# A change to a kernel

A Trainium2 kernel in Tile. Each change is traced through the code before it is run; then its result is given, and at the end why.

## The inputs

From the reference program:

~~~python
D_MODEL = 1024
BATCH = 1
SEQ = 1024
DEPTH = 1
HEAD_DIM = 64
A_HEADS = 8
A_Q_RANK = 256
A_V_LATENT = 128
IDX_HEADS = 8
IDX_DIM = 64
B_HEADS = 8
D_FF = 2816
MAX_TOPK = 256
Q_BLOCK = 128
ROPE_THETA = 10000.0
EPS = 1e-6
A_WIDTH = A_HEADS * HEAD_DIM
B_WIDTH = B_HEADS * HEAD_DIM
IN_SPLITS = (A_Q_RANK, HEAD_DIM, A_V_LATENT, IDX_DIM, IDX_HEADS,
             B_WIDTH, B_WIDTH, B_WIDTH, D_MODEL, D_MODEL)
IN_COLS = sum(IN_SPLITS)
kernel_name = 'hybrid_dsa_stickbreak_macaron'
_drawn_inputs = setup_inputs
def setup_inputs(seed: int = 0) -> dict:
    key = jax.random.key(seed)
    ks = jax.random.split(key, 24)
    f32 = jnp.float32
    def w(k, shape, fan_in):
        return jax.random.normal(k, shape, f32) * (fan_in ** -0.5)
    def gain(k, shape):
        return 1.0 + 0.02 * jax.random.normal(k, shape, f32)
    L = DEPTH
    return {
        'x': jax.random.normal(ks[0], (BATCH, SEQ, D_MODEL), f32),
        'positions': jnp.broadcast_to(jnp.arange(SEQ, dtype=jnp.int32), (BATCH, SEQ)),
        'g_ffn1': gain(ks[1], (L, D_MODEL)),
        'w1_gate': w(ks[2], (L, D_MODEL, D_FF), D_MODEL),
        'w1_up': w(ks[3], (L, D_MODEL, D_FF), D_MODEL),
        'w1_down': w(ks[4], (L, D_FF, D_MODEL), D_FF),
        'g_mix': gain(ks[5], (L, D_MODEL)),
        'w_in': w(ks[6], (L, D_MODEL, IN_COLS), D_MODEL),
        'g_cq': gain(ks[7], (L, A_Q_RANK)),
        'w_uq_a': w(ks[8], (L, A_Q_RANK, A_WIDTH), A_Q_RANK),
        'w_q_idx': w(ks[9], (L, A_Q_RANK, IDX_HEADS * IDX_DIM), A_Q_RANK),
        'g_q_a': gain(ks[10], (L, HEAD_DIM)),
        'g_k_a': gain(ks[11], (L, HEAD_DIM)),
        'w_uv_a': w(ks[12], (L, A_HEADS, A_V_LATENT, HEAD_DIM), A_V_LATENT),
        'w_o_a': w(ks[13], (L, A_WIDTH, D_MODEL), A_WIDTH),
        'w_o_b': w(ks[14], (L, B_WIDTH, D_MODEL), B_WIDTH),
        'w_out': w(ks[15], (L, D_MODEL, D_MODEL), D_MODEL),
        'g_ffn2': gain(ks[16], (L, D_MODEL)),
        'w2_gate': w(ks[17], (L, D_MODEL, D_FF), D_MODEL),
        'w2_up': w(ks[18], (L, D_MODEL, D_FF), D_MODEL),
        'w2_down': w(ks[19], (L, D_FF, D_MODEL), D_FF),
    }
def setup_inputs(seed=0):
    import zlib
    import numpy as np
    out = dict(_drawn_inputs(seed))
    spreads = {}
    factors = {'g_ffn1': 5.455, 'g_mix': 5.095, 'g_cq': 8.0, 'g_q_a': 8.0, 'g_k_a': 8.0, 'g_ffn2': 7.616}
    for name, (base, spread) in spreads.items():
        noise = np.random.default_rng([zlib.crc32(name.encode()), seed]).standard_normal(out[name].shape)
        drawn = base * np.exp(spread * noise) if base else spread * noise
        out[name] = __import__('jax').numpy.asarray(drawn.astype(out[name].dtype))
    for name, factor in factors.items():
        out[name] = (out[name] * factor).astype(out[name].dtype)
    return out
~~~

## The kernel

This version passes the check below. Parts that the changes do not touch are left out, as marked.

~~~python
from contextlib import ExitStack
from collections import defaultdict
from math import prod
import random
import concourse.bass as bass
import concourse.tile as tile
from concourse import mybir
from concourse._compat import with_exitstack
from concourse.masks import make_identity
F32 = mybir.dt.float32
F32R = mybir.dt.float32r
I32 = mybir.dt.int32
# ... lines 13 to 19 left out
PSUM = bass.MemoryType.PSUM
DRAM = bass.MemoryType.DRAM
PE, DVE, ACT, POOL, SP = "PE", "DVE", "Activation", "Pool", "SP"
P = 128
S = 1024
D = 1024
NT = S // P
ND = D // P
DFF = 2816
NF = DFF // P
H = 8
HD = 64
QR = 256
# ... lines 33 to 38 left out
C_CQ, C_KA, C_QB, C_KB, C_VB, C_GA, C_GB = 0, 256, 520, 1032, 1544, 2056, 3080
# ... lines 40 to 57 left out
    def __init__(self, weave, tiles, tag, bufs, shape=(P, 512), dt=F32):
        self.weave, self.tiles, self.tag, self.bufs, self.shape, self.dt, self.live = weave, tiles, tag, bufs, list(shape), dt, []
# ... lines 60 to 67 left out
        w.held[t.tensor.name] = holds
        self.live = (self.live + [t])[-self.bufs:]
# ... lines 70 to 73 left out
class Weave:
    HOP = 0.15
    def __init__(self, nc):
# ... lines 77 to 79 left out
        self.by, self.held, self.marks = {}, defaultdict(int), {}
        self.streams, self.own, self.last = [], None, 0.0
# ... lines 82 to 104 left out
        by = self.by.get(name)
        return 0.0 if by == eng else 0.35 if by == PE else self.HOP
    def flush(self):
        traced = self.nc.cur_bb.bb.instructions
        for i in traced[self.seen:]:
            eng = str(i.engine).split(".")[-1]
# ... lines 111 to 123 left out
            else:
# ... lines 125 to 132 left out
                if not any(a.space == PSUM for a in outs + ins) and (max(a.free_size() for a in outs + ins) > H or eng == DVE and len(reads) > 1):
                    pace = 0.5 if len(reads) < 2 else 0.1
                    if eng == POOL:
                        self.shared = self.shared[-3:] + [(t, t + cost)]
                        self.free[DVE] += (1 - pace) * min(cost, max(self.sbuf - t, 0.0))
                    if eng == DVE:
                        for a, z in self.shared:
                            cost += max(min((z - max(a, t)), (t + cost - max(a, t)) / pace), 0.0) * (1 - pace)
                        self.sbuf = t + cost
                t += cost
                self.free[eng] = self.last = t
# ... lines 144 to 170 left out
        return t
    def spawn(self, gen, rank=1, own=None):
        s = Stream(gen, rank, own or self.own)
        self.streams.append(s)
        self.step(s)
        return s
    def step(self, s):
        own, self.own = self.own, s.own
        try:
            s.need = next(s.gen)
            if not isinstance(s.need, tuple):
                s.need = s.need,
        except StopIteration:
            self.flush()
            s.end = self.last + self.HOP
            self.streams.remove(s)
        self.own = own
    def run(self, own):
        while any(s.own == own for s in self.streams):
            self.flush()
            best = None
            for s in self.streams:
                eng, *needs = s.need
                ready = max(self.when(needs, eng), s.since)
                if ready < float("inf"):
                    rank = next((n for n in needs if isinstance(n, int)), s.rank if eng == PE else min(s.rank, 1))
                    slack = next((n for n in needs if isinstance(n, float)), 0.0)
                    key = max(ready, self.free[eng] if eng != SP else 0.0), rank, ready + slack
                    if best is None or key < best[0]:
                        best = key, s
            assert best, [(s.gen.__name__, s.need) for s in self.streams]
            best[1].since = best[0][0]
            self.step(best[1])
@with_exitstack
def trunk(ctx, tc, x, positions, g_ffn1, w1_gate, w1_up, w1_down, g_mix, w_in, g_cq, w_uq_a, w_q_idx,
          g_q_a, g_k_a, w_uv_a, w_o_a, w_o_b, w_out, g_ffn2, w2_gate, w2_up, w2_down, inv_freq, out):
    nc = tc.nc
    cst = ctx.enter_context(tc.tile_pool(name="cst", bufs=1))
    small = ctx.enter_context(tc.tile_pool(name="small", bufs=4))
    dram = ctx.enter_context(tc.tile_pool(name="dram", bufs=1, space=DRAM))
    ctx.enter_context(tc.tile_pool(name="edge", bufs=1, side="right")).tile([P, 8], F32, name="edger")
    outer = ctx.enter_context(tc.tile_pool(name="outer", bufs=1, side="right"))
    def rawt(name):
        return outer.tile([P, 1024], F32, tag="raw", name=name, bufs=2)
    def wt(name):
        return outer.tile([P, 1024], F32R, tag="w", name=name, bufs=4)
    hpool = []
    def ht(name, dt=F32R):
        return hpool[-1].tile([P, 1024], dt, tag="h", name=name, bufs=16)
    def sm(name, n=1, dt=F32, bufs=4):
        return small.tile([P, n], dt, name=name, bufs=bufs)
    cst.tile([P, 24], F32, name="edgel")
    ident = cst.tile([P, P], F32, name="ident")
    make_identity(nc, ident)
    cst.tile([P, 16], F32, name="pad")
    mhalf = cst.tile([P, H], F32, name="mhalf")
    nc.vector.memset(mhalf, -0.5)
    def column(g, n, name):
        t = cst.tile([P, n], F32, name=name)
        nc.sync.dma_start(t, g[0].rearrange("(k p) -> p k", p=P))
        return t
    def rsqrt(ss, n, dim):
        ms = sm("ms", n)
        nc.vector.tensor_scalar(ms, ss, 1.0 / dim, EPS, op0=ALU.mult, op1=ALU.add)
# ... lines 235 to 244 stand in the diff
        nc.gpsimd.tensor_tensor(wl[:, 0:n], raw[:, 0:n], f32(wh[:, 0:n]), op=ALU.subtract)
        return wh, wl
    def kview(k, n):
        return lambda raw: (raw[:, 0:k * n].rearrange("p (k f) -> p k f", k=k), k * n)
    def wcols(w, c0, n, k0, k, nm, **kw):
        return split(w[0, k0 * P:(k0 + k) * P, c0:c0 + n].rearrange("(k p) f -> p k f", p=P), nm, kview(k, n), **kw)
    def mm3(ps, ah, al, bh, bl, first, last):
        nc.tensor.matmul(ps, ah, bh, start=first, stop=False)
        nc.tensor.matmul(ps, ah, bl, start=False, stop=False)
        nc.tensor.matmul(ps, al, bh, start=False, stop=last)
    def chunks(nk):
        first = 512 if nk - 512 >= 256 or nk <= 512 else nk - 256
        return [(c0, min(first, nk) if not c0 else nk - first) for c0 in range(0, nk, first)]
    def in_turn(*sources):
        order = [f for n in range(max(n for f, n in sources)) for f, m in sources if n < m]
        at = [0]
        def tile_(name):
            at[0] += 1
            return order[(at[0] - 1) % len(order)](name)
        return tile_
    def banks(psum, first=None):
        at = [0]
        def bank(name, letter=None):
            if letter is None:
                letter = "abcd"[at[0] % 4]
                at[0] += 1
            return (first if first and letter == "a" else psum).tile([P, 512], F32, tag=letter, name=name, bufs=2)
        return bank
    def normed(xs, nm, place):
        xn = []
        for t, xt in enumerate(xs):
            xnt = place(f"{nm}xn{t}")
            ss = sm("ss")
            nc.scalar.activation(xnt, xt, AF.Square, accum_out=ss)
            rs = rsqrt(ss, 1, D)
            nc.vector.tensor_scalar(xnt, xt, rs, None, op0=ALU.mult)
            xn.append(xnt)
        return xn
    def turned(xn, k, bank):
        ps = bank("pst")
        for j in range(4):
            nc.tensor.transpose(ps[:, j * P:(j + 1) * P], xn[j][:, k * P:(k + 1) * P], ident)
        return ps
    def turned_half(xn, gcol, bank, half, hi, lo, ks=range(ND)):
        cols = slice(half * 512, half * 512 + 512)
        for k in ks:
            ps = turned(xn, k, bank)
            nc.scalar.activation(hi[k][:, cols], ps, AF.Copy, scale=gcol[:, k:k + 1])
            nc.vector.scalar_tensor_tensor(lo[k][:, cols], ps, gcol[:, k:k + 1], f32(hi[k][:, cols]),
                                           op0=ALU.mult, op1=ALU.subtract)
    def parts(nm):
        return [ht(f"{nm}hi{k}") for k in range(ND)], [ht(f"{nm}lo{k}") for k in range(ND)]
    FACTORS = {1: ("A11", "B11"), 2: ("A12", "B21"), 3: ("S4", "B22"), 4: ("A22", "T4"),
               5: ("S1", "T1"), 6: ("S2", "T2"), 7: ("S3", "T3")}
    HI, LO = slice(0, 512), slice(512, 1024)
    def halve(t, src, eng=None):
        nc.scalar.activation(t[:, HI], src, AF.Copy)
        (eng or nc.gpsimd).tensor_tensor(t[:, LO], src, f32(t[:, HI]), op=ALU.subtract)
        return t
    class Right:
        ROWS = {"B11": (0, 0), "B21": (0, 1), "B12": (1, 0), "B22": (1, 1)}
        def __init__(self, g, bank, gains, yt, ct, tt, ts, spare, nm):
            self.g, self.bank, self.gains, self.yt, self.ct = g, bank, gains, yt, ct
            self.tt, self.ts, self.spare, self.nm = tt, ts, spare, nm
# ... lines 309 to 312 left out
        def gain(self, first=0):
            rows = self.gains(f"{self.nm}g")[0:ND, 0:P]
            nc.sync.dma_start(rows, self.g[0].rearrange("(k p) -> k p", p=P))
# ... lines 316 to 318 left out
            nc.tensor.transpose(ps, rows, ident[0:ND, 0:ND])
# ... lines 320 to 331 left out
        def norm(self, t):
            xt = self.x[t]
            for c, out_ in ((slice(0, 1024), xt),) if self.half else ((HI, self.y[0, 0][t]), (LO, self.y[0, 1][t])):
# ... lines 335 to 338 left out
        def turn(self, n, letters="abcd", less=None, between=0, also=None):
            if n not in self.B:
                self.operands(n)
            rows, out = self.y[self.ROWS[n]], []
            for k in range(4):
                ps = self.bank("pst", letters[k % len(letters)])
                for j in range(4):
                    nc.tensor.transpose(ps[:, j * P:(j + 1) * P], rows[j][:, k * P:(k + 1) * P], ident)
# ... lines 347 to 351 left out
                self.keep([(t[:, HI], ps)])
                self.less([t[:, LO]], [ps], [f32(t[:, HI])])
# ... lines 354 to 371 left out
        def kept(self):
            both = [f32(self.ts(f"{self.nm}raw{k}")) for k in range(4)]
            self.raw = {"T1": [t[:, LO] for t in both], "T3": [t[:, HI] for t in both]}
        def kept2(self):
            self.raw["T4"] = [self.ct(f"{self.nm}r21{k}") for k in range(4)]
        def low(self, n, eng):
            if n not in self.B:
                self.operands(n)
            for t, r in zip(self.B[n], self.raw[n]):
                nc.scalar.activation(t[:, HI], r, AF.Copy)
            for t, r in zip(self.B[n], self.raw[n]):
                eng.tensor_tensor(t[:, LO], r, f32(t[:, HI]), op=ALU.subtract)
    def loader(raw, nm):
        def load(w, f, name):
# ... lines 386 to 389 left out
        return load
    def ffn_in(nm, R, wg, wu, raw, op, sums, ct, bank, staged, rows, first=None, beside=lambda n, ins: None):
        B, load = R.B, loader(raw, nm)
        def left_sides(rs, name, pinned, early=False):
            A11, A12, A21, A22 = (r[:, q] for r in rs for q in (HI, LO))
            O = {n: op(f"{name}{n}") for n in ("A11", "S2", "S3", "S1", "A12", "A22", "S4")}
            s1, s2, s3, s4 = (sums(f"{name}s{n}") for n in range(1, 5))
            in_turn_ = tc.keep_in_program_order if pinned else lambda i: i
            if early:
                halve(O["A11"], A11)
            def rest():
# ... lines 401 to 404 left out
                for n, src in (("A11", A11), ("S2", s2), ("S3", s3), ("S1", s1), ("A12", A12), ("A22", A22), ("S4", s4))[early:]:
                    halve(O[n], src)
                return O
            return rest if early else rest()
        def times(a, b, ps, start=True):
            for k in range(4):
                c, l = slice(k * P, (k + 1) * P), slice(512 + k * P, 512 + (k + 1) * P)
                nc.tensor.matmul(ps, a[:, c], b[k][:, HI], start=start and k == 0, stop=False, skip_group_check=True)
                nc.tensor.matmul(ps, a[:, c], b[k][:, LO], start=False, stop=False, skip_group_check=True)
                ins = nc.tensor.matmul(ps, a[:, l], b[k][:, HI], start=False, stop=k == 3, skip_group_check=True)
            return ins
        def mul(O, n, ps, start=True):
            a, b = FACTORS[n]
            beside("1675243".index(str(n)), times(O[a], B[b], ps, start))
        def products(O, name, nxt):
# ... lines 420 to 432 left out
            tc.keep_in_program_order(nc.vector.tensor_add(u3, u3, pd))
# ... lines 434 to 441 left out
        def opening(raws, rows, nxt):
            A = [dict(zip(("A11", "A12", "A21", "A22"), (r[:, q] for r in rs for q in (HI, LO)))) for rs in raws]
# ... lines 444 to 473 left out
            for t, n in enumerate((("A11",), ("A12",), (), ())):
                R.keep(copies[1 + 2 * t:3 + 2 * t], nc.vector)
                if 4 - t <= len(rows):
                    R.stat(rows[t + len(rows) - 4])
# ... lines 478 to 480 left out
            S = {n: sums(f"{nm}s{n}") for n in ("S1", "S2", "S3", "S4")}
            A11, A12, A21, A22 = (A[1][n] for n in ("A11", "A12", "A21", "A22"))
            nc.vector.tensor_add(S["S1"], A21, A22)
            nc.vector.tensor_sub(S["S2"], S["S1"], A11)
            A[1].update(S)
            for t in rows:
# ... lines 487 to 501 left out
            nc.gpsimd.tensor_sub(S["S3"], A11, A21)
            nc.gpsimd.tensor_sub(S["S4"], A12, S["S2"])
            left(1, "S3")
            R.less(r["T2"], R.turn("B22", "bcdc"), r["T1"])
            R.low("T1", nc.gpsimd)
            half(0, 1, 0, "d")
            half(1, 1, 0, "b")
            R.low("T2", nc.vector)
            left(1, "S4", "A22")
            half(0, 1, 1)
            gate(0, 1)
            half(1, 1, 1)
            gate(1, 1)
            R.less(r["T3"], r["T2"], r["T3"])
            pb = bank("pb", "b")
            up(6, pb)
            R.low("T3", nc.vector)
            nc.vector.tensor_add(u2, u2, pb)
            nxt = nxt()
            pd = bank("pd", "d")
            up(5, pd)
            u3 = ct(f"{nm}u3")
            nc.vector.tensor_add(u3, u2, pd)
            R.less(r["T4"], r["T4"], r["T2"])
            pc = bank("pc", "c")
            up(7, pc)
            R.low("T4", nc.vector)
            nc.vector.tensor_mul(sg[0, 0], sg[0, 0], pa)
            nc.vector.tensor_add(u3, u3, pc)
            nxt = nxt()
            up(3, pd, False)
            c12 = ct(f"{nm}c12")
            nc.vector.tensor_add(c12, u2, pd)
            up(4, pc, False)
            nc.vector.tensor_add(u2, u2, pc)
            return [sg[0, 0], sg[0, 1], sg[1, 0], sg[1, 1]], (None, c12, u2, u3), nxt
        def silu(c):
            sg = ct(f"{nm}sg")
            nc.scalar.activation(sg, c[0], AF.Silu)
            for t in c[1:]:
                nc.scalar.activation(t, t, AF.Silu)
            return sg, *c[1:]
        def finish(p, H, S):
            (a11, a21, a12, a22), (s1, s2, s3) = H, S
            nc.vector.tensor_add(s1, a21, a22)
            nc.vector.tensor_sub(s2, s1, a11)
            nc.vector.tensor_sub(s3, a11, a21)
            nc.vector.tensor_sub(a21, a12, s2)
            for n, t in enumerate((a11, a12, a22, s1, s2, s3, a21)):
                nc.sync.dma_start(staged[p][n * P:(n + 1) * P, :], t)
        def lefts(p, e, pinned=False, early=False):
            if p == NF // 2:
                return None
            return left_sides([load((wg, wu)[e], 2 * p + q, f"{nm}{e}r{p}") for q in range(2)], f"{nm}{e}{p}", pinned, early)
        for p in range(NF // 2):
            if not p:
                first = first or [[load(w, q, f"{nm}{e}r0") for q in range(2)] for e, w in enumerate((wg, wu))]
                with tc.manual_schedule(engines={e.engine for e in (nc.tensor, nc.vector, nc.scalar, nc.gpsimd)}):
                    H, u, nxt = opening(first, rows, lambda: lefts(1, 0, early=True))
            else:
                for e, w in enumerate((wg, wu)):
                    u, nxt = products(nxt, f"{nm}{e}", lambda: lefts(p + e, 1 - e, True))
                    if not e:
                        H = silu(u)
            for a, b in zip(H, u):
                if b is not None:
                    nc.vector.tensor_mul(a, a, b)
            finish(p, H, u[1:])
    STAGED = {n: i for i, n in enumerate(("A11", "A12", "A22", "S1", "S2", "S3", "S4"))}
    def ffn_out(nm, xs, wd, raw, op, sums, aux, bank, staged, after):
        A, Bl = slice(0, 512), slice(512, 1024)
        def left(n, p, eng=None):
            src = sums(f"{nm}{n}{p}r")
            nc.sync.dma_start(src, staged[p][STAGED[n] * P:(STAGED[n] + 1) * P, :])
            return halve(op(f"{nm}{n}{p}"), src, eng)
        def rows(f, c=slice(0, 1024)):
            return wd[0, f * P:(f + 1) * P, c]
        def wraw(parts, name):
            t = raw(name)
            at = 0
            for src in parts:
                n = src.shape[-1]
                nc.sync.dma_start(t[:, at:at + n], src)
                at += n
            return t
        def feed(n, p):
            V = nc.vector
            if n == 0:
                w1, w2 = wraw([rows(2 * p)], f"{nm}w1"), wraw([rows(2 * p + 1)], f"{nm}w2")
                t2, t4 = op(f"{nm}T2"), op(f"{nm}T4")
                a, b = sums(f"{nm}t2"), sums(f"{nm}t4")
                V.tensor_sub(a, w1[:, Bl], w1[:, A])
                V.tensor_sub(a, w2[:, Bl], a)
                V.tensor_sub(b, w2[:, A], a)
                return (left("S2", p), halve(t2, a, V)), (left("A22", p, V), halve(t4, b, V))
            if n == 1:
                w1 = wraw([rows(2 * p)], f"{nm}w1")
                t1, b11 = op(f"{nm}T1"), op(f"{nm}B11")
                a = sums(f"{nm}t1")
                V.tensor_sub(a, w1[:, Bl], w1[:, A])
                return (left("S1", p), halve(t1, a, V)), (left("A11", p, V), halve(b11, w1[:, A], V))
            if n == 2:
                w1 = wraw([rows(2 * p, Bl), rows(2 * p + 1, Bl)], f"{nm}w1")
                t3, b22 = op(f"{nm}T3"), op(f"{nm}B22")
                a = sums(f"{nm}t3")
                V.tensor_sub(a, w1[:, Bl], w1[:, A])
                return (left("S3", p), halve(t3, a, V)), (left("S4", p, V), halve(b22, w1[:, Bl], V))
            src = sums(f"{nm}b21")
            nc.sync.dma_start(src, rows(2 * p + 1, A))
            return (left("A12", p), halve(op(f"{nm}B21"), src, V)),
        def onto(x_, ps):
            nc.vector.scalar_tensor_tensor(x_, ps, 0.5, x_, op0=ALU.mult, op1=ALU.add)
        def add(x_, t):
            return lambda: nc.vector.tensor_add(x_, x_, t)
        u2, later = [], []
        for n, ps_ in enumerate(((6, 4), (5, 1), (7, 3), (2,))):
            ps = [[bank(f"p{q}", "abcd"[m]) for m in range(4)] for q in ps_]
            last = NF // 2 - 1
            for p in range(NF // 2):
                for q, (S, T) in enumerate(feed(n, p)):
                    for m in range(4):
                        h, l = slice(m * P, (m + 1) * P), slice(512 + m * P, 512 + (m + 1) * P)
                        nc.tensor.matmul(ps[q][m], S[:, h], T[:, HI], start=p == 0, stop=False)
                        nc.tensor.matmul(ps[q][m], S[:, h], T[:, LO], start=False, stop=False)
                        nc.tensor.matmul(ps[q][m], S[:, l], T[:, HI], start=False, stop=p == last)
                for _ in range(2):
                    if later:
                        tc.keep_in_program_order(later.pop(0)())
                after(n, p)
            half = []
            for m in range(4):
                x11, x12, x21, x22 = (xs[t][:, c] for t in (m, m + 4) for c in (A, Bl))
                if n < 3:
                    s_ = aux(f"{nm}half{n}")
                    nc.scalar.activation(s_, ps[0][m], AF.Copy, scale=0.5)
                    half.append(s_)
                if n == 0:
                    onto(x21, ps[1][m])
                elif n == 1:
                    onto(u2[m], ps[1][m])
                    onto(x11, ps[1][m])
                    later += [add(x21, u2[m]), add(u2[m], s_), add(x12, u2[m]), add(x22, u2[m])]
                elif n == 2:
                    onto(x12, ps[1][m])
                    later += [add(x21, s_), add(x22, s_)]
                else:
                    onto(x11, ps[0][m])
            u2 = u2 or half
            after(n, None)
    def due(n, p):
        return {(0, 4): 4, (0, 5): 5, (0, 6): 6, (0, 7): 7, (1, 0): 0, (1, 1): 1, (1, 2): 2, (1, 3): 3}.get((n, p))
    xd, x2d = (dram.tile([S, D], F32, name=n) for n in ("xd", "x2d"))
    staged = [[dram.tile([7 * P, 512], F32, name=f"staged{n}{p}") for p in range(NF // 2)] for n in range(2)]
    qkd = {nm: dram.tile([512, S], F32, name=f"{nm}d") for nm in ("qh", "ql", "kh", "kl")}
    vd = dram.tile([S + 1, 512], F32, name="vd")
    gd = dram.tile([2 * D, S], F32, name="gd")
    qad = dram.tile([S, D], F32, name="qad")
    kad = [dram.tile([P, S], F32, name=f"ka{p}d") for p in "hl"]
    vad = [dram.tile([P, S], F32, name=f"va{p}d") for p in "hl"]
    vhd = dram.tile([S, 2 * H * HD], F32, name="vhd")
    ybd = [dram.tile([512, S], F32, name=f"yb{p}d") for p in "hl"]
    obd, md = dram.tile([D, S], F32, name="obd"), dram.tile([D, 512], F32, name="md")
    roped, ropeqd = (dram.tile([P, 1024], F32, name=n) for n in ("roped", "ropeqd"))
    cqd = [dram.tile([P, 1024], F32, name=f"cqd{n}") for n in range(2)]
    bd = dram.tile([P, 4224], BF16, name="bd")
    columns = {f"wg{g}": C_GA + g * P for g in (*range(ND, 2 * ND), *range(ND))}
    columns.update((f"wqk{base}{pr}", base + pr * P) for pr in range(4) for base in (C_QB, C_KB))
    split_of = {nm: [dram.tile([P, 1024], F32, name=f"{nm}{part}d") for part in "hl"] for nm in columns}
    rows_of = w_in[0].rearrange("(k p) f -> p k f", p=P)
    put_high, put_low = nc.scalar.dma_start, nc.gpsimd.dma_start
    def latents_of(W, t, ps, ks=range(ND)):
        m = slice(t * P, (t + 1) * P)
        for k in ks:
            wh, wl = (w[:, (k % 4) * QR:(k % 4 + 1) * QR] for w in W[k // 4])
            mm3(ps, h2h[k][:, m], h2l[k][:, m], wh, wl, k == 0, k == ND - 1)
    def latents_normed(c, ps):
        ss = sm("ss")
        nc.scalar.activation(c, ps, AF.Square, accum_out=ss)
        rs = rsqrt(ss, 1, QR)
        nc.vector.tensor_scalar(c, ps, rs, None, op0=ALU.mult)
    def ring(pool):
        op = in_turn((wt, 4), (lambda name: pool.tile([P, 1024], F32R, tag="r", name=name, bufs=NR), NR))
        raw = in_turn((rawt, 2), (lambda name: pool.tile([P, 1024], F32, tag="raw", name=name, bufs=2), 2))
        return op, raw
    def of(pool, tag, bufs, n=1024, dt=F32):
        return lambda name: pool.tile([P, n], dt, tag=tag, name=name, bufs=bufs)
    NR, NC_ = 5, 12
    ctx1, ctxf = ExitStack(), ExitStack()
    fpsum = ctxf.enter_context(tc.tile_pool(name="psf", bufs=1, space=PSUM))
    with tc.tile_pool(name="ring1", bufs=1) as rpool, tc.tile_pool(name="s1", bufs=1) as spool, tc.tile_pool(name="ps1", bufs=1, space=PSUM) as psum:
        op, raw = ring(rpool)
        bank = banks(psum, fpsum)
        sums, pair = of(spool, "s", 5, 512), of(spool, "pair", 2, 512, F32R)
        with tc.tile_pool(name="t1", bufs=1, side="right") as tpool, tc.tile_pool(name="c1", bufs=1) as cpool:
# ... lines 696 to 700 left out
            R = Right(g_ffn1, bank, fp(op), fp(in_turn((c5, 5), (c3, 3))), early, tt, ts, fp(in_turn((pair, 2), (ct, 2))), "a")
# ... lines 702 to 705 left out
            for k, n in enumerate(splits):
                agenda[n].append("split")
                agenda[n + 1].append("store")
                agenda[splits[k - 4] + 3 if k > 3 else k].append("load")
            def behind(ins, *others):
                for o in others:
                    tc.add_manual_dep(o.ins, ins.ins.name, mybir.DependencyInfo(
                        mybir.DependencyClass.Sync, mybir.DependencyReason.DATA), reason="pace")
            def beside(n, ins):
                at, turn[0] = turn[0], turn[0] + 1
                for step in agenda.pop(at, ()):
                    if step == "load":
# ... lines 718 to 720 left out
                        behind(ins, nc.sync.dma_start(raw.rearrange("p (k f) -> p k f", f=P),
                                                      rows_of[:, c // P:(c + 512) // P, columns[nm]:columns[nm] + P]))
                    elif step == "split":
                        nm, c, raw = held.pop(0)
                        hi = late("swh")
                        behind(ins, nc.scalar.activation(hi, raw, AF.Copy))
                        nc.vector.tensor_tensor(raw, raw, f32(hi), op=ALU.subtract)
                        halved.append((nm, c, raw, hi))
                    else:
                        nm, c, raw, hi = halved.pop(0)
                        behind(ins, *(nc.sync.dma_start(d[:, c:c + 512], part)
                                      for d, part in zip(split_of[nm], (f32(hi), raw))))
            def rows(t):
                xs.append(fp(tt if t > 3 else ts)(f"x{t}"))
                nc.sync.dma_start(xs[t], x[0, t * P:(t + 1) * P, :])
            load = loader(raw, "a")
            for t in range(4):
                rows(t)
                if t == 1:
                    R.gain(20)
            first = [[load(w, q, f"a{e}r0") for q in range(2)] for e, w in enumerate((w1_gate, w1_up))]
            for t in range(4, NT):
                rows(t)
            gcolm = column(g_mix, ND, "gcolm")
            gcolq = column(g_cq, QR // P, "gcolq")
            R.place(xs[0:4], 0)
            R.stat(0)
            for t in range(4):
                if t < 3:
                    R.stat(t + 1)
                R.norm(t)
            R.second = lambda: R.place(xs[4:8], 1, sums)
            ffn_in("a", R, w1_gate, w1_up, raw, op, sums, ct, bank, staged[0], range(4), first, beside)
            assert not agenda and not held and not halved and not pieces
        hpool.append(tc.tile_pool(name="hpool", bufs=1, side="right"))
        hstack = ExitStack()
        hpool[0] = hstack.enter_context(hpool[0])
        pool = ctx1.enter_context(tc.tile_pool(name="x1", bufs=1))
        lat = of(ctx1.enter_context(tc.tile_pool(name="lat", bufs=1, side="right")), "c", 4, 512)
        sx = of(pool, "n", 4)
        def rope_tables():
            rope = sx("rope")
            cos2 = rope[:, 0:512].rearrange("p (t d) -> p t d", t=NT)
            sin2 = rope[:, 512:1024].rearrange("p (t d) -> p t d", t=NT)
            ropeq = sx("ropeq")
            qcos = ropeq[:, 0:512].rearrange("p (t d) -> p t d", t=NT)
            qsin = ropeq[:, 512:1024].rearrange("p (t d) -> p t d", t=NT)
            posi = cst.tile([P, NT], I32, name="posi")
            nc.sync.dma_start(posi, positions[0].rearrange("(t p) -> p t", p=P))
            posf = cst.tile([P, NT], F32, name="posf")
            tc.keep_in_program_order(nc.vector.tensor_copy(posf, posi))
            freq = pool.tile([P, 32], F32, name="freq")
            nc.sync.dma_start(freq, inv_freq.partition_broadcast(P))
            gq = pool.tile([P, HD], F32, name="gq")
            nc.sync.dma_start(gq, g_q_a[0].partition_broadcast(P))
            tmp = sx("ropet")
            ang, n_, nh, nl = (tmp[:, j * 256:(j + 1) * 256] for j in range(4))
            a3 = lambda a: a.rearrange("p (t d) -> p t d", t=NT)
            nc.vector.tensor_mul(a3(ang), bc(posf, 2, 32), bc(freq, 1, NT))
            MAG = 12582912.0
            nc.vector.tensor_scalar(n_, ang, 1.0 / TWO_PI, MAG, op0=ALU.mult, op1=ALU.add)
            nc.vector.tensor_scalar(n_, n_, -MAG, None, op0=ALU.add)
            nc.vector.tensor_scalar(nh, n_, 1.0 / 2048, MAG, op0=ALU.mult, op1=ALU.add)
            nc.vector.tensor_scalar(nh, nh, -MAG, 2048.0, op0=ALU.add, op1=ALU.mult)
            nc.vector.tensor_sub(nl, n_, nh)
            for c in _pieces(TWO_PI, (10, 23, 36)):
                for part in (nh, nl):
                    nc.vector.scalar_tensor_tensor(ang, part, -c, ang, op0=ALU.mult, op1=ALU.add)
            def wrap(a, m):
                nc.vector.tensor_scalar(m, a, PI, -TWO_PI, op0=ALU.is_gt, op1=ALU.mult)
                nc.vector.tensor_add(a, a, m)
                nc.vector.tensor_scalar(m, a, -PI, TWO_PI, op0=ALU.is_lt, op1=ALU.mult)
                nc.vector.tensor_add(a, a, m)
            P32 = 3.1415925
            wrap(ang, n_)
            nc.vector.tensor_scalar(nh, ang, PI / 2, None, op0=ALU.add)
            wrap(nh, n_)
            for a in (ang, nh):
                nc.vector.tensor_scalar(a, a, P32, -P32, op0=ALU.min, op1=ALU.max)
            nc.scalar.activation(sin2[:, :, 32:64], a3(ang), AF.Sin)
            nc.vector.tensor_scalar(sin2[:, :, 0:32], sin2[:, :, 32:64], -1.0, None, op0=ALU.mult)
            nc.scalar.activation(cos2[:, :, 0:32], a3(nh), AF.Sin)
            nc.vector.tensor_copy(cos2[:, :, 32:64], cos2[:, :, 0:32])
            tc.keep_in_program_order(nc.vector.tensor_scalar(gq, gq, HD ** -0.5, None, op0=ALU.mult))
            nc.vector.tensor_mul(qcos, cos2, bc(gq, 1, NT))
            for a in range(2):
                nc.vector.tensor_mul(qsin[:, :, a * 32:a * 32 + 32], sin2[:, :, a * 32:a * 32 + 32],
                                     bc(gq[:, (1 - a) * 32:(1 - a) * 32 + 32], 1, NT))
# ... lines 809 to 815 stand in the diff
        def after(n, p):
            t = due(n, p)
            if t is not None:
                tc.keep_in_program_order(nc.sync.dma_start(xs[t], x[0, t * P:(t + 1) * P, :]))
            if n == 1 and p == 3:
# ... lines 821 to 826 stand in the diff
            if n == 3 and p in range(5, 9):
                turned_half(rows, gcolm, bank, 1, *h2, range(2 * p - 10, 2 * p - 8))
# ... lines 829 to 836 stand in the diff
            nc.sync.dma_start(Rka[j].rearrange("p (k f) -> p k f", k=4), rows_of[:, 4 * j:4 * j + 4, C_KA:C_KA + 256])
        nc.sync.dma_start(Rwi.rearrange("p (k f) -> p k f", k=ND), rows_of[:, :, C_KA + 256:C_KA + NW])
        h2h, h2l = h2
        rows = normed(xs[0:4], "m0", sx)
        def latent_rows(half, banks_):
            for q in range(0, 4, 2):
                c = lat(f"cqn{half}{q}")
                for j in range(2):
                    latents_normed(c[:, j * QR:(j + 1) * QR], banks_(q + j))
                put_low(cqd[half][:, q * QR:(q + 2) * QR], c)
        def one(q):
            ps = bank("pscq")[:, 0:QR]
            latents_of(Wcq, 4 + q, ps)
            return ps
        latent_rows(1, one)
        outer_ = in_turn(*[(lambda name, letter=letter: bank(name, letter), 1) for letter in "ab"])
        turned_half(rows, gcolm, outer_, 0, *h2)
        four = [bank("pscq", "cd"[q % 2])[:, 0:QR] for q in range(4)]
        for k in range(ND):
            for q in range(4):
                latents_of(Wcq, q, four[q], (k,))
        latent_rows(0, lambda q: four[q])
        keep_rows(range(4))
        ctx1.close()
    STEP = 2.0 ** -12
    WI = cst.tile([P, NT, H], F32, name="WI")
    groups = ((4, 3, 2), (7, 6, 5))
    order = groups[0] + groups[1]
    boff = {}
    o = 0
    for i in order:
        boff[i] = o
        o += (i + 1) * P
    fp = tc.tile_pool(name="sf", bufs=1)
    psm = tc.tile_pool(name="psm", bufs=1, space=PSUM)
    with fp as fpool, psm as psum, tc.manual_schedule(
            engines={nc.tensor.engine, nc.vector.engine, nc.scalar.engine, nc.gpsimd.engine}):
        weave = Weave(nc)
        give, spawn, mark = weave.give, weave.spawn, weave.mark
        ended = [0.0]
        def place(name, side, t=0.0):
            stack, used, t = ExitStack(), [], max(ended + [t])
            pool = stack.enter_context(tc.tile_pool(name=name, bufs=1, side=side))
            def tiles(name, tag, bufs, dt=F32, shape=(P, 1024)):
                used.append(pool.tile(list(shape), dt, tag=tag, name=name, bufs=bufs))
                weave.base[used[-1].tensor.name] = t
                return used[-1]
            def close():
                weave.flush()
                assert not any(weave.held[u.tensor.name] for u in used), name
                ended.append(max(weave.done[u.tensor.name] for u in used) + weave.HOP)
                stack.close()
            tiles.close = close
            return tiles
        def tiles_of(pool):
            return lambda name, tag, bufs, dt, shape: pool.tile(list(shape), dt, tag=tag, name=name, bufs=bufs)
        def ring_of(place, tag, bufs, shape=(P, 1024), dt=F32):
            return Ring(weave, place, tag, bufs, shape, dt)
        ubank, vbank, wbank = (ring_of(tiles_of(psum), tag, bufs, (P, 512)) for tag, bufs in (("u", 3), ("v", 2), ("w", 1)))
        fbank = ring_of(tiles_of(fpsum), "a", 2, (P, 512))
        evr = ring_of(tiles_of(fpool), "ev", 3, (P, 512), F32R)
        oraw, ow = ring_of(tiles_of(outer), "raw", 2), ring_of(tiles_of(outer), "w", 4, dt=F32R)
        keep = place("ss", "right", 9.0)
        junks = [keep(f"junk{e}", f"junk{e}", 1, dt) for e, dt in (("v", U8), ("a", BF16))]
        hidden = keep("hidden", "hidden", 1, mybir.dt.int8, (P, S))
        score, here, HQ, KV, QA, BIAS, UV, VT, Y = {}, {}, [], [], {}, {}, [], {}, []
        def weights(w, c0, n, k0, k, nm, raws=None, ws=None, before=None):
            def stream():
# ... lines 905 to 914 left out
                rv, m = kview(k, n)(raw)
                nc.sync.dma_start(rv, w[0, k0 * P:(k0 + k) * P, c0:c0 + n].rearrange("(k p) f -> p k f", p=P))
# ... lines 917 to 930 left out
        class Feed:
            def __init__(self, *of):
                self.todo, self.coming, self.last = list(of), [], None
            def __call__(self):
                while self.todo and len(self.coming) < 3:
                    last, self.last = self.last, "got" + self.todo[0][-1]
                    self.coming.append(weights(*self.todo.pop(0), before=last))
# ... lines 938 to 940 left out
        sets = [(w_in, base + pr * P, P, 0, ND, f"wqk{base}{pr}") for pr, (base, *_) in todo]
        beside_v = [f"wqk{base}{pr}" for pr, (base, *_) in (todo[0], todo[4])]
        sets[4:4] = [(w_in, C_VB + 256, 256, 4 * j, 4, f"wvb1{j}") for j in range(2)]
        sets += [(w_in, C_GA + g * P, P, 0, ND, f"wg{g}") for g in gates]
# ... lines 945 to 960 left out
        def proj_v(n):
# ... lines 962 to 965 left out
            else:
                W = Wvb
# ... lines 968 to 1063 left out
        def fillers():
# ... lines 1065 to 1080 left out
            for g in gates:
# ... lines 1082 to 1085 left out
                for half in range(2):
# ... lines 1087 to 1090 left out
                    if g == gates[-1] and half:
                        mark("rows")
# ... lines 1093 to 1099 left out
        def topk(group, gi):
# ... lines 1101 to 1104 left out
            T, cand, m = tl("T", I32), tl("cand", I32), tl("m", I32)
# ... lines 1106 to 1127 left out
            def by_sign(bits):
                yield DVE
                nc.vector.tensor_scalar(T, T, -2147483648, None, op0=ALU.bitwise_or)
                for bit in bits:
                    nc.vector.tensor_scalar(cand, T, 1 << bit, None, op0=ALU.bitwise_or)
# ... lines 1133 to 1144 left out
                    nc.vector.scalar_tensor_tensor(T, m, bit, T, op0=ALU.logical_shift_left, op1=ALU.bitwise_or)
                nc.vector.tensor_scalar(T, T, 0x7FFFFFFF, None, op0=ALU.bitwise_and)
            nc.vector.memset(T, 0)
# ... lines 1148 to 1151 left out
            nc.vector.tensor_scalar(lo16, T, 0xFFFF, None, op0=ALU.bitwise_and)
            nc.vector.tensor_scalar(hi16, T, 16, None, op0=ALU.logical_shift_right)
# ... lines 1154 to 1158 left out
            Tf, cf = T.bitcast(F32), cand.bitcast(F32)
# ... lines 1160 to 1246 left out
        oraw.live = list(Rka)
        for raw in Rka:
            weave.held[raw.tensor.name] = 1
        weave.own = "more"
        ow.live = [w for W in Wvb for w in W]
# ... lines 1252 to 1267 left out
        def split_out(ps, hi, lo, scale=1.0, gain=None):
# ... lines 1269 to 1276 left out
        def latents():
            rows = [sring(f"cqn{half}") for half in range(2)]
            for half in (1, 0):
                nc.sync.dma_start(rows[half], cqd[half])
                nc.sync.dma_start(*((rope, roped), (ropeq, ropeqd))[1 - half])
            for half in (1, 0):
                cqn, outs = rows[half], []
                cols = slice(half * 512, half * 512 + 512)
                for j in range(2):
                    yield PE, cqn, vbank
                    ps = vbank("pscqt")
                    for q in range(4):
                        nc.tensor.transpose(ps[:, q * P:(q + 1) * P], cqn[:, q * QR + j * P:q * QR + (j + 1) * P], ident)
# ... lines 1290 to 1492 left out
        def masks():
# ... lines 1494 to 1498 left out
            last = hidden[:, S - P:S]
            nc.gpsimd.affine_select(last, last, pattern=[[-1, P]], compare_op=ALU.is_gt, fill=1.0, base=0,
# ... lines 1501 to 1538 left out
        def stick(outs, left, nk):
            yield DVE, *outs, left, hidden
            back, ones = left[:, 0:nk][:, ::-1], hidden[:, S - nk:S][:, ::-1]
# ... lines 1542 to 1567 left out
        def v_loads():
            for h in range(H):
# ... lines 1570 to 1572 left out
                for t, r in ((prior, 0), (now, 1)):
                    nc.sync.dma_start(t.rearrange("p (j d) -> p j d", j=NT),
                                      vd[r:r + S, h * HD:(h + 1) * HD].rearrange("(j p) d -> p j d", p=P))
# ... lines 1576 to 1773 left out
        def latent_out(yp, g, h):
# ... lines 1775 to 1780 left out
            nc.scalar.activation(y[:, HI], yt, AF.Copy)
            yield DVE, yt, y
            nc.vector.tensor_sub(y[:, LO], yt, f32(y[:, HI]))
            give(yt)
        def latent_products(g, h, tiles, pts, outs):
            yield PE, wbank, f"vh{g}{h}", late(2)
            yp, vh = wbank("pso"), VH[g, h]
            for n, (runs, _) in enumerate(tiles):
# ... lines 1789 to 1792 left out
                for j, q, at in runs:
                    last = n == len(tiles) - 1 and (j, q, at) == runs[-1]
                    for part in (0, 512):
                        c = part + at * P
                        nc.tensor.matmul(yp[:, q * P:512], vh[j], pt[:, c:c + (4 - q) * P], start=j == 0 and not part,
                                         stop=last and part > 0, skip_group_check=True)
# ... lines 1799 to 1832 left out
        def value_rows():
            yield SP, "rows", "o"
            for half, p in order_:
                yb[half, p] = t = ht(f"yb{half}{p}")
                for n, part in ((0, HI), (1, LO)):
# ... lines 1838 to 1841 left out
        def gate_load(row, r, half, ob=False):
# ... lines 1843 to 1850 left out
            else:
                held = [source("both")]
                tiles = [held[0][:, c] for c in (HI, LO)]
# ... lines 1854 to 1858 left out
        def gated(ps, load, row, half, to):
# ... lines 1860 to 1863 left out
            yield POOL, o, load
# ... lines 1865 to 1869 left out
        def merged(ps, load, row, half, to):
            yield DVE, ps, evr, load
# ... lines 1872 to 1881 left out
        def project(nm, rows, halves, outs):
            for d in range(0, ND, 2):
# ... lines 1884 to 1886 left out
                for half in halves:
                    for e in range(2):
                        high, low = rows(half)
# ... lines 1890 to 1903 left out
        def outputs():
            yield PE, "y1", "c"
            outs = []
            yield from project("ob", lambda half: [[yb[half, p][:, part] for p in range(4)] for part in (HI, LO)], (1, 0), outs)
            yield PE, "ya00"
            yield from project("oa", lambda half: [[t[:, part] for t in Y[0]] for part in (HI, LO)], (0,), outs)
# ... lines 1910 to 1920 left out
    with ctxf, tc.tile_pool(name="ring2", bufs=1) as rpool, tc.tile_pool(name="ps6", bufs=1, space=PSUM) as psum:
        op, raw = ring(rpool)
        bank = banks(psum, fpsum)
        with tc.tile_pool(name="m0", bufs=1) as mpool:
            M0 = []
            for d in range(0, ND, 2):
                wh, wl = first.pop(0) if first else wcols(w_o_a, d * P, 2 * P, 0, 4, f"woa{d}")
                for e in range(2):
# ... lines 1929 to 1933 left out
                    for k in range(4):
                        c = slice((2 * k + e) * P, (2 * k + e + 1) * P)
                        mm3(ps, wh[:, c], wl[:, c], Y[1][k][:, HI], Y[1][k][:, LO], k == 0, k == 3)
# ... lines 1937 to 1954 left out
            def project(half, M, xs, between=None):
                for n in range(2):
# ... lines 1957 to 1968 left out
                    for j in range(0, ND, 2):
                        Ws[j] = wcols(w_out, n * 512, 512, j, 2, f"wout{half}{n}{j}", rawt=raw, wt=op)
# ... lines 1971 to 1990 left out
            def merged():
                for d in range(0, ND, 2):
# ... lines 1993 to 1995 left out
                    M1.extend(halve(tt(f"m1{d + q}"), m[:, c], nc.vector) for q, c in enumerate((HI, LO)))
            project(0, M0, x0, merged)
        sums = of(ctx3.enter_context(tc.tile_pool(name="s2", bufs=1)), "s", 7, 512)
        with tc.tile_pool(name="c2", bufs=1) as cpool:
            ct = of(cpool, "c", NC_, 512)
            x1 = residual(1)
            R = Right(g_ffn2, bank, fp(op), ct, ct, tt, ts, in_turn((sums, 3), (ct, 1)), "b")
# ... lines 2003 to 2020 left out
        with tc.tile_pool(name="x2", bufs=1) as pool:
# ... lines 2022 to 2025 left out
            def after(n, p):
                t = due(n, p)
                if t is not None:
                    tc.keep_in_program_order(nc.sync.dma_start(xs[t], x2d[t * P:(t + 1) * P, :]))
# ... lines 2030 to 2033 left out
                if n == 3 and p is None:
                    result(range(4), HI)
            ffn_out("b", xs, w2_down, raw, op, sums, of(pool, "u", 8, 512), bank, staged[1], after)
        ctx3.close()
_INS = ['x', 'positions', 'g_ffn1', 'w1_gate', 'w1_up', 'w1_down', 'g_mix', 'w_in', 'g_cq', 'w_uq_a', 'w_q_idx',
# ... lines 2039 to 2061 left out
~~~

## The check

Each version is built for the chip and then run in the instruction-level simulator with its race detector on. The run must end, and the outputs must be finite and agree with the reference within bounds. A version can fail by a data race, a semaphore race, a deadlock, NaN or inf, wrong values, a read of memory that it has not written, or a refusal by the build. The simulator fills memory that was never written with NaN and refuses most reads of bytes that still belong to an earlier tile. Tile gives a tile its slot at its first write; tiles of one tag take their slots in the order in which the code first writes them, while other ready work may be reordered; a deadlock over slots is found when the kernel is built.

## Change 1, to the kernel above

~~~diff
--- before.py
+++ after.py
@@ -235,10 +235,10 @@
         rs = sm("rs", n)
         nc.gpsimd.tensor_tensor(rs, ms, mhalf[:, 0:n], op=ALU.pow)
         return rs
-    def split(src, nm, view, rawt=rawt, wt=wt):
+    def split(src, nm, view, rawt=rawt, wt=wt, pin=lambda i: i):
         raw = rawt(nm + "r")
         rv, n = view(raw)
-        nc.sync.dma_start(rv, src)
+        pin(nc.sync.dma_start(rv, src))
         wh = wt(nm + "h")
         nc.scalar.activation(wh[:, 0:n], raw[:, 0:n], AF.Copy)
         wl = wt(nm + "l")
@@ -809,7 +809,7 @@
             for t, d in ((rope, roped), (ropeq, ropeqd)):
                 nc.sync.dma_start(d, t)
         xs = [pool.tile([P, 1024], F32, tag="x", name=f"x{t}", bufs=8) for t in range(NT)]
-        h2, rows = [], []
+        h2, rows, Wcq = [], [], []
         def keep_rows(ts):
             for t in ts:
                 nc.sync.dma_start(xd[t * P:(t + 1) * P, :], xs[t])
@@ -821,6 +821,9 @@
                 rope_tables()
             if n == 2 and p is None:
                 h2.extend(parts("m"))
+            if n == 3 and p in (0, 1):
+                Wcq.append(wcols(w_in, C_CQ, QR, 4 * p, 4, f"wcq{p}", rawt=raw, pin=tc.keep_in_program_order,
+                                 wt=lambda name: rpool.tile([P, 1024], F32R, tag="r", name=name, bufs=NR)))
             if n == 3 and p == 3:
                 rows.extend(normed(xs[4:8], "m1", sx))
                 keep_rows(range(4, NT))
@@ -829,8 +832,6 @@
         aux = of(pool, "u", 8, 512)
         sums = in_turn((sums, 5), (lambda name: f32(pair(name)), 2))
         ffn_out("a", xs, w1_down, raw, op, sums, aux, bank, staged[0], after)
-        Wcq = [wcols(w_in, C_CQ, QR, 4 * j, 4, f"wcq{j}", rawt=raw,
-                     wt=lambda name: rpool.tile([P, 1024], F32R, tag="r", name=name, bufs=NR)) for j in range(2)]
         Wvb = [wcols(w_in, C_VB, 256, 4 * j, 4, f"wvb0{j}") for j in range(2)]
         Rka, Rwi = [rawt(f"wka{j}r") for j in range(2)], cst.tile([P, 8 * ND], F32, name="wir")
         for j in range(2):
~~~

### Trace

1. The diff, hunk by hunk.
 - `split` gains `pin`, applied to the load `nc.sync.dma_start(rv, src)`; the default is the identity.
 - `Wcq` becomes a list beside `h2, rows`.
 - `after` appends one `wcols(...)` at n = 3 for p = 0 and p = 1: one tile from `raw`, and two tiles (high, low) of `rpool` tag "r" with `bufs=NR`.
 - The old list after `ffn_out` goes; it made the same two weight pairs with j in place of p.

2. Names and indices. `wcols` passes `**kw` to `split`, so `pin`, `rawt` and `wt` arrive there. Its rows are `4 * p`, giving 0 and 4 as j did. `latents_of` reads `W[k // 4]`, which is `Wcq[0]` then `Wcq[1]`, filled in that order, and `one` runs after `ffn_out`. `tc.keep_in_program_order` already wraps other `nc.sync.dma_start` calls in `after`. The contents are therefore right if the tiles get slots.

3. Staging tiles. Do the two `raw` tiles stall anything? At n = 3 `feed` takes its source from `sums`, not `raw`, and each raw tile is released once `activation` and the GpSimd subtract have read it. Both of those read SBUF only, which is legal for GpSimd. No block there beyond the "r" slots of the outputs.

4. How long do the "r" tiles live? The last readers of `Wcq` are `latents_of(Wcq, q, four[q], (k,))`. These read `h2h[k][:, m]` for t = 0..3, written by `turned_half(rows, gcolm, outer_, 0, *h2)`, whose rows come from `normed(xs[0:4], "m0", sx)`. The rows of `xs[0:4]` get `onto(x11, ps[0][m])` at n = 3, after the p loop has ended with `stop=p == last`. So all four Wcq tiles stay live until every matmul of n = 3 is finished. This is a data dependency that reordering cannot shorten.

5. Who else uses tag "r" in that time? `ring` builds `op = in_turn((wt, 4), (... tag="r" ..., NR))` with NR = 5. `order` by hand: n = 0..3 give w, r each, and n = 4 gives r alone. The cycle is w r w r w r w r r, length 9, with two adjacent r entries at positions 7 and 8.

6. At n = 3, `feed` returns `(left("A12", p), halve(op(f"{nm}B21"), src, V))`: two consecutive `op` calls per p, left first. The start position moves by 2 mod 9 per trip. The Wcq calls use their own lambda and do not advance this counter. The start at p = 0 depends on counts in lines partly left out; does that matter?

7. Trips. NF // 2 = 11, so p runs 0..10.
 - p = 0: pair, matmuls, then `after(3, 0)` takes two r slots.
 - p = 1: pair, matmuls, then `after(3, 1)` takes two more. Four of five are now held.
 - p = 2..10: nine pairs. Since 2 and 9 are coprime, their starts are all nine positions, each once, whatever the offset. One pair starts at position 7 and is (r, r).

8. At that trip, S (A12) and T (B21) both need "r" slots, and one slot of five is left. S is first written by `nc.scalar.activation(t[:, HI], src, AF.Copy)` and takes it once the prior r tile is freed. T's first write then needs a second. S is freed only after `nc.tensor.matmul(ps[q][m], S[:, h], T[:, HI], ...)`, which needs T. The Wcq tiles are freed only after all of n = 3, by step 4. The wait closes on itself.

9. Could the order of first writes escape it? Within the tag, first writes follow the code, so Wcq's four come before the tiles of p = 2..10 and cannot be put off behind them. Were slots handed out strictly by rotation, the block would come even sooner, so the free choice of slot is the kinder reading and still fails. The `w` tag does not help, since the tile's tag is fixed by `in_turn`.

10. The old placement had no such case: Wcq's r tiles were first written after all op tiles of `ffn_out`, which drain by themselves.

11. Weighing. Values, operands and DRAM accesses show no fault. The slot cycle of steps 7 and 8 is certain on every schedule and independent of the hidden offset. It should be met when the scheduler allocates slots, so the forecast is a deadlock found at build.

Verdict before the run: it deadlocks (chance of passing: 4 in 100).

### Result

The version deadlocked.

~~~text
DeadlockException: Deadlock detected!
Tile wqk10320h_7056 (needed by I-7058, InstDMACopy from kernel.py::912) is waiting for a slot of tag 'w' of pool 'outer' (bufs=4); all of that tag's slots are held by wvb00h_5997, wvb00l_5999, wvb01h_6003, wvb01l_6005.
Tile aB21_5976 (needed by I-5977, InstActivation from kernel.py::301) is waiting for a slot of tag 'r' of pool 'ring1' (bufs=5); all of that tag's slots are held by aA1210_5973, wcq0h_5663, wcq0l_5665, wcq1h_5693, wcq1l_5695.
Tile wqk5200h_7052 (needed by I-7054, InstDMACopy from kernel.py::912) is waiting for a slot of tag 'raw' of pool 'outer' (bufs=2); all of that tag's slots are held by wka0r_6007, wka1r_6008.
If the tiles on a line above must be live at the same time, raise bufs= for their tag or give some of them another tag.
  line 2058, in kernel: with _tile.TileContext(nc, schedule_with_timeline_sim=True) as tc:
~~~

## Trying a fix

Steps 7 and 8 found it. Here the (r, r) pair is aA1210 and aB21 at p = 10: wcq0h, wcq0l, wcq1h, wcq1l and aA1210 fill `bufs=5`. The repair must leave two "r" slots until that pair is written, without enlarging the pool.

~~~diff
--- before.py
+++ after.py
@@ -822,6 +822,6 @@
             if n == 2 and p is None:
                 h2.extend(parts("m"))
-            if n == 3 and p in (0, 1):
-                Wcq.append(wcols(w_in, C_CQ, QR, 4 * p, 4, f"wcq{p}", rawt=raw, pin=tc.keep_in_program_order,
+            if n == 3 and p in (0, NF // 2 - 1):
+                Wcq.append(wcols(w_in, C_CQ, QR, 4 * len(Wcq), 4, f"wcq{len(Wcq)}", rawt=raw, pin=tc.keep_in_program_order,
                                  wt=lambda name: rpool.tile([P, 1024], F32R, tag="r", name=name, bufs=NR)))
             if n == 3 and p == 3:
~~~

Only two of the five "r" slots are held from p = 0 to p = 10, so any pair fits. The second weight pair is written after the last operands, whose matmuls need nothing from it. `len(Wcq)` gives rows 0 and 4, and the `raw` and `op` rotations keep their order. The remaining risk is the second pinned load holding up the SP queue; everything printed before it can finish without it, so a pass is likely. Chance of passing: 88 in 100.

The patched version passed the check.

The pass confirms that holding two Wcq tiles until p = 10 cures the fault; the patched version was not run on a chip. It adds no ordering edge, but gives up the second pair's overlap with trips 2 to 9. "The repair must leave two "r" slots" is too strong: with an `op` that never draws r twice running, one free "r" slot would be enough. A larger `bufs=` or another tag, which the message offers, would also break the cycle if SBUF has the room.

## Why change 1 failed

The rule, from the message ("all of that tag's slots are held") and the matmul's own reads: the tiles that outlive the loop and already hold slots when a product's operands are first written, and the tiles that this product reads together, have to fit in the tag's slots at every trip. Before the change, `Wcq` came after `ffn_out`, so its first writes followed those of every `op` tile, and these drain without it.

On a chip. The build stops while the instructions are being ordered, so no program exists and nothing reaches a chip.

The trace in hindsight. The trace's forecast was right, by the real cause. Step 8 decided it, resting on the lifetimes of step 4 and the count of step 7.

Step 6 left the start offset open because of left-out lines, and step 7 rightly made it irrelevant. The result settles it: the pair at p = 10 started at position 7. Nine trips earlier, p = 1 started there too, and its (r, r) pair fitted beside the first two Wcq tiles. The patched version relies on the same room at p = 10. Step 9's remark on strict rotation is an unneeded supposition, not run.

To carry over. When a change moves long-lived tiles earlier into a loop that shares their tag, subtract them from `bufs=` until their last reader and step the loop's tile cycle through every trip, looking for one trip that needs more slots than remain.
